# A change to a kernel

A Trainium2 kernel in raw Bass. Each change is traced through the code before it is run; then its result is given, and at the end why.

## The inputs

From the reference program:

~~~python
D_MODEL = 1024
BATCH = 1
SEQ = 256
DEPTH = 2
CHUNK = 64
N_MIXERS = 2
N_A_LAYERS = (DEPTH + 1) // 2
N_B_LAYERS = DEPTH // 2
EPS = 1e-6
RET_HEADS = 4
RET_QK_DIM = D_MODEL // RET_HEADS
RET_V_DIM = 2 * RET_QK_DIM
RET_V_WIDTH = RET_HEADS * RET_V_DIM
RET_IN_WIDTH = 2 * D_MODEL + 2 * RET_V_WIDTH
ROPE_BASE = 10000.0
SGU_BLOCK = 128
SGU_GROUPS = 8
SGU_FFN = 6 * D_MODEL
SGU_HALF = SGU_FFN // 2
SGU_GROUP_DIM = SGU_HALF // SGU_GROUPS
PEER_HEADS = 8
PEER_NKEYS = 128
PEER_EXPERTS = PEER_NKEYS * PEER_NKEYS
PEER_KEY_DIM = 256
PEER_HALF = PEER_KEY_DIM // 2
PEER_TOPK = 16
PEER_TOKEN_BLOCK = 128
DEPTH_2 = 1
MEM_LEN = 256
ATT_WIDTH = D_MODEL // 2
HEAD_DIM = 64
N_ATT_HEADS = ATT_WIDTH // HEAD_DIM
CONV_WIDTH = D_MODEL - ATT_WIDTH
CONV_K = 3
DILATED_PATTERNS = ((128, 1), (512, 4), (2048, 16))
N_MEM_HEADS = 4
MEM_HEAD_DIM = D_MODEL // N_MEM_HEADS
D_FF = 4 * D_MODEL
NORM_EPS = 1e-6
NEG_INF = -1e30
IN_COLS = 3 * ATT_WIDTH + 3 * CONV_WIDTH
def setup_inputs(seed=0):
    out = dict(first_inputs(seed))
    for name, value in second_inputs(seed + 1).items():
        if name != "x":
            out[name + "_2"] = value
    return out
def setup_inputs(seed=0):
    import zlib
    import numpy as np
    out = dict(_drawn_inputs(seed))
    spreads = {}
    factors = {'sgu_b_in': 4.619,
     'sgu_ln_g': 4.043,
     'sgu_ln_b': 7.774,
     'g_mix_2': 3.757,
     'g_attn_out_2': 8.0,
     'g_conv_out_2': 8.0,
     'g_xattn_2': 8.0,
     'g_mem_2': 8.0,
     'g_mlp_2': 4.993,
     'g_final_2': 2.736}
    for name, (base, spread) in spreads.items():
        noise = np.random.default_rng([zlib.crc32(name.encode()), seed]).standard_normal(out[name].shape)
        drawn = base * np.exp(spread * noise) if base else spread * noise
        out[name] = __import__('jax').numpy.asarray(drawn.astype(out[name].dtype))
    for name, factor in factors.items():
        out[name] = (out[name] * factor).astype(out[name].dtype)
    return out
~~~

## The kernel

This version passes the check below. Parts that the changes do not touch are left out, as marked.

~~~python
import collections
from contextlib import ExitStack
import numpy as np
import concourse.bass as bass
from concourse import mybir
F32 = mybir.dt.float32
F32R = mybir.dt.float32r
BF16 = mybir.dt.bfloat16
I32 = mybir.dt.int32
U32 = mybir.dt.uint32
ALU = mybir.AluOpType
ACT = mybir.ActivationFunctionType
AX_X = mybir.AxisListType.X
P = 128
D = 1024
S = 256
TT = S // P
KD = D // P
EPS = 1e-6
CHUNK = 64
RET_HEADS = 4
# ... lines 22 to 32 left out
HEADS = 8
# ... lines 34 to 40 left out
BK = 4
# ... lines 42 to 63 left out
ALL = [(t, g) for t in range(TT) for g in range(2)]
# ... lines 65 to 77 left out
def pick_slots():
    opened = 2 * [{0: (0, 1, 2, 3, 4, 8, 6, 7), OPEN_AT: (5,)}]
    at, before, held = [], [], {}
# ... lines 81 to 92 left out
MODS = [(0, 1), (0, 0), (1, 0), (1, 1), (0, 2), (0, 3), (0, 4), (0, 5), (1, 2), (1, 3), (1, 4), (1, 5)]
# ... lines 94 to 97 left out
def ada_places():
    place, before, held = [], [], {}
# ... lines 100 to 118 left out
    out += [("o_mem", c) for c in range(2)] + [("up", c) for c in range(8)] + [("down", c) for c in range(2)]
    return numbered(out)
def small_in_order():
    def turned(n):
# ... lines 123 to 129 stand in the diff
        out += [("scores", l, c, t) for c in range(4) for t in range(TT)] + mods(7 + 4 * l)
        if l == 1:
            out += turned(6)
        if l == 0:
            out += turned(2) + mods(8, 9)
            out += [("mixed", b) for b in range(CU // 2)] + mods(10)
# ... lines 136 to 143 left out
def two_blocks(nc, w, out):
    MATS = matrices(w)
    blocks, first_block_of = [], {}
# ... lines 147 to 151 left out
        for n, kb in sorted(places, key=lambda place: place[1]) if inner > 1 else places:
            blocks.append(ap[n, kb].rearrange("p (k n) -> p k n", k=BK))
    SUM = sums_in_order()
    SMALL = small_in_order()
# ... lines 156 to 158 left out
    for (name, _, kt, ns) in MATS:
# ... lines 160 to 178 left out
    ADA_AT, ADA_BEFORE = ada_places()
    with ExitStack() as ctx:
        def sb(name, shape, dt=F32):
            return ctx.enter_context(nc.sbuf_tensor(name, shape, dt))
        def sem(name):
            return ctx.enter_context(nc.semaphore(name))
# ... lines 185 to 199 left out
        ones = sb("ones", [P, P])
        junk_base = (nc.sbuf_base + 31) // 32 * 32
        junk = sb("junk", [P, D], BF16)
        ss = sb("ss", [P, TT])
        ms = sb("ms", [P, TT])
        eps = sb("eps", [P, 2])
        root = sb("root", [P, TT])
        rstd = sb("rstd", [P, TT])
        hp = [sb("head_even", [P, 8]), sb("head_odd", [P, 8])]
# ... lines 209 to 220 stand in the diff
        r_qT, r_kT = at("r_qT", 4096, KD, S), at("r_kT", 6144, KD, S)
        r_ygT = (at("r_yg_high", 4096, 16, S, dt=F32R), at("r_yg_low", 8192, 16, S, dt=F32R))
        r_v, r_h, r_g = at("r_v", 8192, TT, 2048), at("r_h", 4096, TT, D), at("r_g", 12288, TT, 2048)
        r_sT, r_decay = at("r_sT", 16384, RET_HEADS, 384), at("r_decay", 17920, RET_HEADS, 384)
# ... lines 225 to 227 left out
        early_raw = [at("early_scores", 6144, BK, BN), nc.alloc_sbuf_tensor_at("early_mod", [P, BK, BN], F32, offset=mod_base + 12288)[:]]
# ... lines 229 to 269 left out
        part, ss_last = ms, hp[1][:, 0:TT]
        final_gain, mix_gain, x_gain, f_gain, out_gain = gain[:, 0, :], mod[:, 1, 1, :], gain[:, 1, :], gain[:, 0, :], gain[:, 1, :]
        pair = [ctx.enter_context(nc.psum_tensor(f"pair{i}", [P, 2, 512], F32)) for i in range(3)]
# ... lines 273 to 275 left out
        t_high = sem("t_high")
        w_used = sem("w_used")
        sum_ready = sem("sum_ready")
        sum_taken = [sem(f"sum_taken{i}") for i in range(3)]
        small_ready = sem("small_ready")
        small_taken = [sem(f"small_taken{i}") for i in range(2)]
        x_in, c_in, cst_in, bias_in = sem("x_in"), sem("c_in"), sem("cst_in"), sem("bias_in")
        rope_in, decay_in = sem("rope_in"), sem("decay_in")
        gain_in = [sem("gain_in0"), sem("gain_in1")]
        mix_gain_in, half_ready, x_half = sem("mix_gain_in"), sem("half_ready"), sem("x_half")
        head_ready, head_taken = sem("head_ready"), sem("head_taken")
# ... lines 287 to 293 stand in the diff
        mod_gain_in, mod_gain_used = sem("mod_gain_in"), sem("mod_gain_used")
        kv_ready, kv_taken, mem_gain_in = sem("kv_ready"), sem("kv_taken"), sem("mem_gain_in")
        rope_ang, rope_raw, rope_ready = sem("rope_ang"), sem("rope_raw"), sem("rope_ready")
        scores_ready = sem("scores_ready")
# ... lines 298 to 318 left out
        def own(eng, step):
            count, pending = [0], {}
            def did(ins, signal=step, value=None):
                if signal is step:
                    count[0] += 1
                    value = count[0]
                ins.then_inc(signal, 1)
                pending[signal.name] = (signal, value)
            def settle():
                for signal, value in pending.values():
                    eng.wait_ge(signal, value)
                pending.clear()
            return did, settle
        def wait_block_free(eng, old):
            if old in ends_sum:
                which, value = ends_sum[old]
                eng.wait_ge(kv_ready if which == "kv" else sum_ready, value)
            else:
                eng.wait_ge(w_used, old + 1 - sum(e <= old for e in ends_sum))
# ... lines 338 to 342 left out
        def taken_small(name):
            i = SMALL[name]
            return small_taken[i % 2], i // 2 + 1
        def sum_of(name):
            return pair[SUM[name] % 3]
        def small_of(name):
            return small[SMALL[name] % 2]
# ... lines 350 to 371 left out
        for j in range(len(ADA_AT)):
            ahead = 3 if j < 6 * KD else 2
            start = R - 1 if j < 6 * KD else first_block_of[("sgu_v", 6)] + 3
            loaded_after[max(start, taken_after[j - ahead] + 2 if j >= ahead else 0)].append(j)
        behind_rows = {first_block_of[("sgu_v", 6)] + 2: TT * PICKS, first_block_of[("w_in", 2)] + 2: 2 * TT * PICKS}
        def load_ada(eng, j):
            (l, part), k, old = MODS[2 + j // KD], j % KD, ADA_BEFORE[j]
# ... lines 379 to 385 stand in the diff
                eng.wait_ge(scores_ready, RET_HEADS)
            eng.dma_start(ada_rows[ADA_AT[j]], w["ada_w"][l, k * P:(k + 1) * P, part * D:(part + 1) * D]).then_inc(ada_landed[j][0], 16)
        def mod_of(v):
            l, part = MODS[v]
            return mod[:, part // 3, part % 3, :]
        def norm_count(n, t):
            return TT * NORM[n] + t + 1
        def h_count(n, t, g):
            return 2 * TT * NORM[n] + (2 * g + t if n in BY_HALVES else 2 * t + g) + 1
        def half(g):
            return slice(g * 512, (g + 1) * 512)
        def wait_mod(eng, v):
            for half in range(2):
                eng.wait_ge(*taken_small(("mod", v, half)))
        block = ctx.enter_context(nc.Block())
        bc = lambda ap, shape: ap.broadcast_to(shape)
# ... lines 402 to 409 stand in the diff
            for i in range(limit):
                if raw_before[i] is not None:
                    wait_block_free(sp, raw_before[i])
                if i in early:
                    l = query_first.index(i - 4 - early[i] + R)
                    if early[i] == R:
                        sp.wait_ge(sum_ready, SUM[("sgu_out", 1) if l else ("ret_out", 1)] + 1)
                    else:
                        sp.wait_ge(h_ready, h_count(1 + 2 * l, 1, 1))
# ... lines 419 to 424 stand in the diff
                    load_ada(sp, j)
            for t in range(TT):
                sp.wait_ge(out_ready, t + 1)
                sp.dma_start(out[0, t * P:(t + 1) * P, :], f_out[:, t, :]).then_inc(out_done, 16)
            sp.wait_ge(out_done, 16 * TT)
        @block.gpsimd
        def _(pool):
            def load_gain(dst, row, signal):
                pool.dma_start(dst, bc(row.rearrange("(a d) -> a d", a=1), [P, D])).then_inc(signal, 16)
            def gathers(l):
                for s in range(TT * PICKS):
# ... lines 436 to 439 left out
                    if s == OPEN_AT:
                        pool.wait_ge(small_ready, SMALL[("scores", l, 3, TT - 1)] + 1)
# ... lines 442 to 450 left out
                    if s == 6:
                        pool.wait_ge(sum_ready, SUM[("query", l, 1)] + 1)
# ... lines 453 to 478 left out
            def load_gain_and_bias(v):
                l, part = MODS[v]
# ... lines 481 to 516 left out
        def _(pe):
# ... lines 518 to 521 left out
            def open_small(name):
                i = SMALL[name]
                if i >= 2:
                    pe.wait_ge(small_taken[i % 2], i // 2)
            def split(i):
                pe.wait_ge(w_low, i + 1)
                return ring_high[:, high_at[i]], raw_lows[raw_at[i]]
            def tile_of(lhs, k, t):
                return lhs[:, t, k, :] if len(lhs.shape) == 4 else lhs[:, k, t * P:(t + 1) * P]
            def tile_product(acc, mat, n, step, kb, lhs, t, first, last):
                high, low = split(block_of(mat, n, step))
                for k in range(BK):
                    kk = kb * BK + k
# ... lines 535 to 539 left out
            def rows_product(name, mat, n, lhs, kt, before=None, apart=0):
# ... lines 541 to 545 left out
                for step in range(len(order) - apart):
# ... lines 547 to 550 left out
                    mm.then_inc(sum_ready if step == end else w_used, 1)
                for t in range(TT if apart else 0):
                    for step in range(len(order) - apart, len(order)):
# ... lines 554 to 556 left out
                        if t == TT - 1:
                            mm.then_inc(sum_ready if step == end else w_used, 1)
                    if t == 0:
                        mm.then_inc(half_ready, 1)
            def columns_product(name, mat, n, rhs, kt=KD, before=None, parts=None, during=None, tiles=range(4)):
                parts = range(kt // BK) if parts is None else parts
                if 0 in parts and 0 in tiles:
                    open_sum(name)
                acc = sum_of(name)
                for kb in parts:
# ... lines 567 to 569 left out
                    high, low = split(i)
                    for nt in tiles:
                        if during and kb == parts[0]:
                            during(nt)
                        for k in range(BK):
                            kk = kb * BK + k
                            n_tile = slice(nt * P, (nt + 1) * P)
                            for j, (a, b) in enumerate(((high, rhs[0]), (high, rhs[1]), (low, rhs[0]))):
                                mm = nc.tensor.matmul(acc[:, nt // 2, nt % 2 * S:(nt % 2 + 1) * S], a[:, k, n_tile], b[:, kk, :],
                                                      start=(kk == 0 and nt % 2 == 0 and j == 0), stop=(kk == kt - 1 and j == 2),
# ... lines 580 to 601 stand in the diff
                for half in range(2):
                    name = ("mod", v, half)
                    open_small(name)
# ... lines 605 to 615 stand in the diff
                open_small(name)
                for _ in range(count):
                    nc.tensor.matmul(small_of(name)[:, :].rearrange("p (a b) -> p a b", b=P), ident[:],
                                     ones[:].unsqueeze(1).broadcast_to([P, 4, P]), start=True, stop=True)
            def keep_warm(name, count):
                open_sum(name)
                for _ in range(count):
                    nc.tensor.matmul(sum_of(name)[:, 0, :].rearrange("p (a b) -> p a b", b=P), ident[:],
                                     ones[:].unsqueeze(1).broadcast_to([P, 4, P]), start=True, stop=True)
            def turn_group(n, h, t, g):
# ... lines 626 to 631 left out
                mm.then_inc(small_ready, 1)
            def turn_rows(n, h, tiles=range(TT)):
                if TT - 1 in tiles:
                    keep_running(("hT", n, tiles[0], 0), FILL.get(n, 0))
# ... lines 636 to 638 left out
            def first_tile(n, name, mat, c, step):
                if step == 0:
                    open_sum(name)
                    for g in range(2):
                        pe.wait_ge(*taken_small(("hT", n, 0, g)))
                tile_product(sum_of(name), mat, c, step, step, hT, 0, step == 0, step == 1)
            def second_tile(n, name, mat, c):
                for step in range(2):
                    pe.wait_ge(*taken_small(("hT", n, 1, step)))
                    tile_product(sum_of(name), mat, c, step, step, hT, 1, step == 0, step == 1).then_inc(sum_ready if step else w_used, 1)
# ... lines 649 to 653 left out
            def parts_of_hT(n):
                def wait(kb):
                    for t in range(TT):
                        pe.wait_ge(*taken_small(("hT", n, t, kb)))
                return wait
            def wait_hT(n):
                for t in range(TT):
# ... lines 661 to 668 stand in the diff
                        sum_mod(SUM_BEFORE[c])
                    rows_product(("ret_in", c), ("ret_in",), c, hT, KD)
                for h in range(RET_HEADS):
                    name = ("ret_s", h)
                    pe.wait_ge(*taken_sum(("ret_in", h // 2)))
                    pe.wait_ge(*taken_sum(("ret_in", 2 + h // 2)))
# ... lines 675 to 682 left out
                    mm.then_inc(small_ready, 1)
                for h in range(RET_HEADS):
# ... lines 685 to 688 left out
                    pe.wait_ge(*taken_sum(("ret_in", 4 + h)))
                    open_sum(name)
                    acc = sum_of(name)
# ... lines 692 to 694 left out
                    nc.tensor.matmul(acc[:, 1, :], r_sT[:, h, S:S + P], vh[:, 1, :], start=False, stop=True)\
                        .then_inc(sum_ready, 1)
                    if h == RET_HEADS - 2:
                        keep_running(("ygT", 0), 5)
                def turn_head(h):
                    pe.wait_ge(yg_ready, h + 1)
                    for b in (2 * h, 2 * h + 1):
# ... lines 702 to 706 left out
                        mm.then_inc(small_ready, 1)
                def next_head(kb):
                    if kb + 1 < RET_HEADS:
                        turn_head(kb + 1)
                    for b in (2 * kb, 2 * kb + 1):
                        pe.wait_ge(*taken_small(("ygT", b)))
# ... lines 713 to 715 left out
            def peer(l):
# ... lines 717 to 721 left out
                def head_product(l, head):
# ... lines 723 to 725 left out
                    for kb in range(2):
                        for t in range(TT):
                            pe.wait_ge(*taken_small(("hT", n, t, kb)))
                        high, low = split(first_block_of[mat + (0,)] + kb)
                        for nt in (2 * head, 2 * head + 1):
                            for k in range(BK):
                                kk = kb * BK + k
                                n_tile = slice(nt * P, (nt + 1) * P)
                                for j, (a, b) in enumerate(((high, hT[0]), (high, hT[1]), (low, hT[0]))):
                                    mm = nc.tensor.matmul(sum_of(name)[:, head, nt % 2 * S:(nt % 2 + 1) * S], a[:, k, n_tile], b[:, kk, :],
                                                          start=(kk == 0 and nt % 2 == 0 and j == 0), stop=(kk == KD - 1 and j == 2),
                                                          skip_group_check=True)
# ... lines 738 to 772 left out
                def between(s):
                    if s == 2:
                        scores(1)
                    if s in range(2, 34, 2):
                        c, kb, nt = 2 + (s - 2) // 16, (s - 2) // 8 % 2, (s - 2) // 2 % 4
# ... lines 778 to 799 left out
                for i in range(UNITS):
# ... lines 801 to 804 left out
                    acc = sum_of(name)
# ... lines 806 to 822 left out
            def memory_block(c, kb):
# ... lines 824 to 829 left out
                acc = pair[kv_pair]
                high, low = split(first_block_of[("mem_kv", c)] + kb)
                for k in range(BK):
                    kk = kb * BK + k
                    if c < 2:
                        for nt in range(4):
                            n_tile = slice(nt * P, (nt + 1) * P)
                            for j, (a, b) in enumerate(((high, hT[0]), (high, hT[1]), (low, hT[0]))):
                                mm = nc.tensor.matmul(acc[:, nt // 2, nt % 2 * S:(nt % 2 + 1) * S], a[:, k, n_tile], b[:, kk, :],
                                                      start=(kk == 0 and nt % 2 == 0 and j == 0), stop=(kk == KD - 1 and j == 2),
                                                      skip_group_check=True)
# ... lines 841 to 968 left out
            def memory():
                def scores(h):
                    name = ("matt", h)
                    open_sum(name)
                    acc = sum_of(name)
# ... lines 974 to 977 left out
                    mm.then_inc(sum_ready, 1)
# ... lines 979 to 981 left out
                def attend(h):
                    pe.wait_ge(*taken_small(("mattT", h)))
# ... lines 984 to 990 left out
                    mm.then_inc(small_ready, 1)
                def later_heads(kb):
# ... lines 993 to 998 left out
                    for h in (2, 3):
                        pe.wait_ge(*taken_small(("matto", h)))
# ... lines 1001 to 1012 left out
                for h in range(2):
                    pe.wait_ge(*taken_small(("matto", h)))
# ... lines 1015 to 1020 left out
            def mlp():
                for c in range(8):
                    columns_product(("up", c), ("up",), c, hT, before=parts_of_hT(8), during=None if c else turn_late(8, b_h))
                for c in range(2):
                    rows_product(("down", c), ("down",), c, f_a, 32, lambda kb: pe.wait_ge(a_low, kb + 1), apart=2 * c)
            pe.wait_ge(ones_ready, 2)
            pe.wait_ge(cst_in, 16)
# ... lines 1028 to 1034 stand in the diff
            peer(1)
            hybrid()
            memory()
            mlp()
        @block.vector
        def _(dve):
# ... lines 1041 to 1044 left out
            def lows(upto):
                while split_blocks[0] <= upto:
                    i = split_blocks[0]
                    dve.wait_ge(w_high, i + 1)
                    did(V.tensor_tensor(raw_lows[raw_at[i]], raws[raw_at[i]], ring_high[:, high_at[i]].bitcast(F32), ALU.subtract),
                        w_low, i + 1)
                    split_blocks[0] += 1
            lowered = [0]
            def low_of(dst, high, full, name=None, signal=(dve_step, None)):
                lowered[0] += 1
                dve.wait_ge(t_high, lowered[0])
                did(V.tensor_tensor(dst, full, high.bitcast(F32), ALU.subtract), *(taken_small(name) if name else signal))
# ... lines 1057 to 1062 left out
            def adas(count):
                for j in range(ada_done[0], ada_done[0] + count):
                    v, k = 2 + j // KD, j % KD
                    rows = ada_rows[ADA_AT[j]]
# ... lines 1067 to 1071 left out
                    if k == KD - 1 and v > 2:
                        dve.wait_ge(small_ready, SMALL[("mod", v - 1, 1)] + 1)
# ... lines 1074 to 1081 left out
            def scale_row(v):
                scaled[0] += 1
                dve.wait_ge(mod_gain_in, 16 * scaled[0])
                for half in range(2):
                    name, part = ("mod", v, half), slice(half * 512, (half + 1) * 512)
                    dve.wait_ge(small_ready, SMALL[name] + 1)
# ... lines 1088 to 1115 left out
            def finish_tile(n, t, h, shift):
                if n in (1, 3) and t == 1:
                    lows_hT(n, ((0, 0), (0, 1)))
                dve.wait_ge(root_ready, norm_count(n, t))
# ... lines 1120 to 1124 left out
            def first_half_scaled(h, scale):
                dve.sem_inc(x_half, 1)
                did(V.tensor_tensor(h[:, :, 0:512], x[:, :, 0:512], bc(scale[:, 0:512].unsqueeze(1), [P, TT, 512]), ALU.mult))
            def wait_tile(name, t):
                if t == 0:
                    dve.wait_ge(half_ready, {("ret_out", 1): 1, ("sgu_out", 1): 2, ("down", 1): 3}[name])
                else:
                    dve.wait_ge(sum_ready, SUM[name] + 1)
            def last_product_and_norm(n, name, tmp, gate, h, scale, shift, shift_mod):
                wait_mod(dve, shift_mod)
                for t in range(TT):
# ... lines 1136 to 1142 left out
                    dve.sem_inc(x_ready, 1)
# ... lines 1144 to 1148 left out
            def product_by_halves(n, name, g, scale):
                dve.wait_ge(sum_ready, SUM[name] + 1)
# ... lines 1151 to 1157 left out
                if g:
                    settle()
                    dve.sem_inc(x_ready, TT)
            def add_product(name, c, tmp, gate=None):
                dve.wait_ge(sum_ready, SUM[name] + 1)
                acc = sum_of(name)
# ... lines 1164 to 1166 left out
                else:
                    did(V.tensor_tensor(tmp, acc[:, :, :], bc(gate[:, c * 512:(c + 1) * 512].unsqueeze(1), [P, TT, 512]), ALU.mult),
                        *taken_sum(name))
                    settle()
                    did(V.tensor_tensor(xc, xc, tmp, ALU.add))
                settle()
            def first_modulations():
# ... lines 1174 to 1214 stand in the diff
                did(V.tensor_copy(r_ang, r_pos))
                settle()
                did(V.tensor_scalar(r_ang, r_ang, col[:, 48:49], None, ALU.mult))
                settle()
# ... lines 1219 to 1231 left out
            def rotate(c):
                name = ("ret_in", c)
                dve.wait_ge(sum_ready, SUM[name] + 1)
                acc = sum_of(name)
# ... lines 1236 to 1247 left out
                did(V.tensor_tensor(d[:, :, 0, :], d[:, :, 0, :], ta, ALU.subtract))
                did(V.tensor_tensor(d[:, :, 1, :], d[:, :, 1, :], tb, ALU.add), rope_ready, c + 1)
                settle()
            def retention():
                for c in range(12):
                    if c == 9:
                        scale_row(3)
# ... lines 1255 to 1260 stand in the diff
                for h in range(RET_HEADS):
                    name = ("ret_s", h)
                    dve.wait_ge(small_ready, SMALL[name] + 1)
                    did(V.tensor_tensor(r_sT[:, h, :], small_of(name)[:, 0:384], r_decay[:, h, :], ALU.mult),
                        *taken_small(name))
                    settle()
                    dve.sem_inc(scores_ready, 1)
# ... lines 1268 to 1273 left out
                for h in range(RET_HEADS):
# ... lines 1275 to 1279 left out
                    dve.wait_ge(*taken_sum(("ret_in", 8 + h)))
# ... lines 1281 to 1287 left out
                    dve.sem_inc(yg_ready, 1)
# ... lines 1289 to 1292 left out
                first = first_block_of[("ret_out", 0)]
# ... lines 1294 to 1303 left out
            def choose(l, i, step):
# ... lines 1305 to 1308 left out
                rows = [p_s[:, h // 2, t, h % 2 * 256 + p * P:h % 2 * 256 + (p + 1) * P] for p in range(2)]
                eqs = [p_eq[:, p, :].rearrange("p (a b) -> p a b", b=TOPK) for p in range(2)]
                chose_before()
                if step == 0:
                    dve.wait_ge(*taken_small(("scores", l, h // 2, t)))
# ... lines 1314 to 1420 left out
            def peer(l):
                n = 1 + 2 * l
                lows_hT(n, ((1, 0), (1, 1)))
                first = query_first[l]
# ... lines 1425 to 1522 left out
            def us_low(b):
                high = s_us[0][:, 2 * b:2 * b + 2, :].rearrange("p f (t i) -> p t f i", i=P)
# ... lines 1525 to 1595 left out
            def hybrid():
                def att_max(b):
                    name, stat = ("att", b), b_stat[:, b % 2]
                    dve.wait_ge(sum_ready, SUM[name] + 1)
                    for t in range(TT):
                        part, keys = slice(t * P, t * P + (t + 1) * P), (t + 1) * P
# ... lines 1602 to 1785 left out
        def _(act):
            did, settle = own(act, act_step)
            A = nc.scalar
            split_blocks = [0]
            def highs(upto):
                while split_blocks[0] <= upto:
                    i = split_blocks[0]
                    if high_before[i] is not None:
                        wait_block_free(act, high_before[i])
                    act.wait_ge(w_in[raw_at[i]], 16 * raw_count[i])
                    did(A.activation(ring_high[:, high_at[i]], raws[raw_at[i]], ACT.Copy), w_high, i + 1)
                    split_blocks[0] += 1
            raised = [0]
# ... lines 1799 to 1821 left out
            def last_half_root(n, t):
                one = slice(t, t + 1)
                act.wait_ge(x_ready, norm_count(n, t))
                square(x[:, t, 512:D], ss_last[:, one])
                did(A.activation(root[:, one], ss_last[:, one], ACT.Sqrt, scale=1.0 / D, bias=part[:, one]), root_ready, norm_count(n, t))
            def tile_root(n, t):
                one = slice(t, t + 1)
                root_table()
                act.wait_ge(x_ready, norm_count(n, t))
# ... lines 1831 to 1850 left out
            def take_hT(n, groups=ALL):
                for t, g in groups:
                    name = ("hT", n, t, g)
                    act.wait_ge(small_ready, SMALL[name] + 1)
                    high_of(hT_high[:, 4 * g:4 * g + 4, t * P:(t + 1) * P],
                            small_of(name)[:, :].rearrange("p (k t) -> p k t", t=P))
            def take_small(name, dst, src):
                act.wait_ge(small_ready, SMALL[name] + 1)
                did(A.activation(dst, src, ACT.Copy), *taken_small(name))
            def take_sum(name, dst, func=ACT.Copy):
                act.wait_ge(sum_ready, SUM[name] + 1)
# ... lines 1862 to 1864 left out
            def take_mod(v):
                for half in range(2):
                    name = ("mod", v, half)
                    take_small(name, mod_of(v)[:, half * 512:(half + 1) * 512], small_of(name)[:, :])
            def retention():
                for c in range(4):
                    highs(block_after(("ret_in",), c))
                    if c == 0:
# ... lines 1873 to 1878 stand in the diff
                    if c == 2:
                        act.wait_ge(h_ready, h_count(0, 1, 1))
                        take_mod(2)
                    take_sum(("ret_in", 4 + c), r_v[:, :, c * 512:(c + 1) * 512])
                for c in range(4):
                    highs(block_after(("ret_in",), 8 + c))
# ... lines 1885 to 1887 left out
                def yg_high(h):
                    for b in (2 * h, 2 * h + 1):
                        act.wait_ge(small_ready, SMALL[("ygT", b)] + 1)
                        high_of(r_ygT[0][:, 2 * b:2 * b + 2, :].rearrange("p f t -> p (f t)"), small_of(("ygT", b))[:, :])
                for h in range(RET_HEADS):
                    act.wait_ge(sum_ready, SUM[("ret_y", h)] + 1)
# ... lines 1894 to 1918 left out
            def peer(l):
# ... lines 1920 to 1930 left out
                first = query_first[l]
# ... lines 1932 to 2084 left out
            def memory():
# ... lines 2086 to 2088 left out
                def exponentials(h):
# ... lines 2090 to 2092 left out
                    for t in range(TT):
                        did(A.activation(n_p[:, h % 2, t, :], sum_of(("matt", h))[:, t, 0:S], ACT.Exp, bias=hp[h % 2][:, 2 + t:3 + t],
                                         scale=rstd[:, t:t + 1], accum_out=hp[h % 2][:, 4 + t:5 + t]), e_ready, 2 * (HEADS + h) + t + 1)
                def turned_and_out(h):
                    for g in (h, h + 1):
                        take_small(("mattT", g), n_pT[:, g % 2, :, :].rearrange("p m t -> p (m t)"), small_of(("mattT", g))[:, :])
                    for g in (h, h + 1):
                        act.wait_ge(small_ready, SMALL[("matto", g)] + 1)
# ... lines 2101 to 2114 left out
            def mlp():
                take_hT(8, ((0, 1), (1, 1)))
                for c in range(8):
                    name = ("up", c)
                    highs(block_after(("up",), c))
                    if c == 0:
                        act.wait_ge(x_ready, norm_count(8, 1))
                        for t in range(TT):
                            square(x[:, t, :], ss[:, t:t + 1])
                        act.sem_inc(root_ready, TT)
                    act.wait_ge(sum_ready, SUM[name] + 1)
# ... lines 2126 to 2129 left out
                    act.sem_inc(relu_ready, 1)
# ... lines 2131 to 2146 left out
            act.sem_inc(root_ready, 1)
            act.dma_start(r_pos, bc(w["positions"], [P, S])).then_inc(rope_in, 16)
            act.wait_ge(rstd_ready, 1)
            for t, g in ALL:
                did(A.activation(r_h[:, t, half(g)], x[:, t, half(g)], ACT.Copy, scale=rstd[:, t:t + 1]), h_ready, h_count(0, t, g))
            for t, g in ALL:
# ... lines 2153 to 2165 stand in the diff
            peer(1)
            hybrid()
            memory()
            mlp()
# ... lines 2170 to 2221 left out
~~~

## The check

Each version is built for the chip and then run in the instruction-level simulator with its race detector on. The run must end, and the outputs must be finite and agree with the reference within bounds. A version can fail by a data race, a semaphore race, a deadlock, NaN or inf, wrong values, a read of memory that it has not written, or a refusal by the build. The simulator fills memory that was never written with NaN and refuses most reads of bytes that still belong to an earlier tile. The race detector takes semaphore waits and drains, with what follows from them, as order. Queue order serves between TensorE's matmuls and transposes, except in the row-tile case below; on another engine it does not order a compute instruction's write after an earlier compute instruction's read, whatever the distance. It also counts as data races, when nothing orders them, two engines on one PSUM bank and 32-partition quadrant, reads included; two matmuls from different row tiles of one tiling mode into one bank and quadrant; and two Pool instructions in which different Q7 cores both read or both write the same 16 partitions, the cores being counted from each operand's start partition. A wait on an engine's compute instruction covers its earlier compute instructions. Most reads of SBUF or PSUM bytes last written under another tensor's name are refused, padding included.

## Change 1, to the kernel above

~~~diff
--- before.py
+++ after.py
@@ -123,7 +123,7 @@
         return [("hT", n, t, g) for t, g in (sorted(ALL, key=lambda p: p[1]) if n in BY_HALVES else ALL)]
     def mods(*vs):
         return [("mod", v, half) for v in vs for half in range(2)]
-    out = turned(0) + [("first_mod", v) for v in range(2)] + mods(2, 3, 4) + [("ret_s", h) for h in range(RET_HEADS)] + mods(5) + [("ygT", b) for b in range(8)] + mods(6)
+    out = turned(0) + [("first_mod", v) for v in range(2)] + [("first_shift",)] + mods(2, 3, 4) + [("ret_s", h) for h in range(RET_HEADS)] + mods(5) + [("ygT", b) for b in range(8)] + mods(6)
     for l in range(2):
         hT = turned(1 + 2 * l)
         out += hT
@@ -209,12 +209,15 @@
         hs = hp[0]
         col = sb("col", [P, 89])
         first_cols = sb("first_cols", [P, 2, KD])
+        shift_parts = sb("shift_parts", [P, KD, 2], F32R)
+        first_fix = sb("first_fix", [P, 4])
         def at(name, offset, *shape, dt=F32):
             assert offset + int(np.prod(shape)) <= ARENA, name
             return nc.alloc_sbuf_tensor_at(name, [P, *shape], dt, offset=arena_base + 4 * offset)[:]
         hT_high, hT_low = at("hT_high", 0, KD, S, dt=F32R), at("hT_low", 2048, KD, S, dt=F32R)
         hT = (hT_high, hT_low)
-        first_rows = [at(f"first{k}", (8192 + 2048 * k) if k < 7 else 2048, 2, D) for k in range(KD)]
+        first_rows = [[at(f"first_scale{k}", (9216 + 2048 * k) if k < 7 else 3072, D) for k in range(KD)],
+                      [at(f"first_shift{k}", (8192 + 2048 * k) if k < 7 else 24576, D) for k in range(KD)]]
         ada_rows = {a: mod[:, a[1] // 3, a[1] % 3, :] if a[0] == "mod" else at(f"ada{a[1]}", a[1], D) for a in sorted(set(ADA_AT))}
         mod_gain, bias_row = gain[:, 0, :], gain[:, 1, :]
         r_xT, r_full = at("r_xT", 6144, KD, S), at("r_full", 4096, KD, S)
@@ -287,7 +290,8 @@
         final_rows, final_sq, final_ms, final_root = sem("final_rows"), sem("final_sq"), sem("final_ms"), sem("final_root")
         c_ready, ones_ready = sem("c_ready"), sem("ones_ready")
         x_ready, root_ready, h_ready = sem("x_ready"), sem("root_ready"), sem("h_ready")
-        first_in = [sem(f"first_in{k}") for k in range(KD)]
+        first_in = [[sem(f"first_in{v}_{k}") for k in range(KD)] for v in range(2)]
+        first_shift_ready, unshifted_used = sem("first_shift_ready"), sem("unshifted_used")
         first_used, rstd_ready, first_cols_ready, first_low = sem("first_used"), sem("rstd_ready"), sem("first_cols_ready"), sem("first_low")
         ada_in = {a: sem(f"ada_in_{a[0]}{a[1]}") for a in ada_rows}
         ada_used, bias_zero = sem("ada_used"), sem("bias_zero")
@@ -379,7 +383,7 @@
             if old is not None:
                 eng.wait_ge(ada_used, old + (1 if old % KD == KD - 1 else 2))
             if j == 0:
-                eng.wait_ge(first_used, KD + 1)
+                eng.wait_ge(first_used, 2 * KD)
             if ADA_AT[j] == ("arena", 21504) and j // KD == 9:
                 eng.wait_ge(v_ready, TT)
             if ADA_AT[j] == ("arena", 17920) and old is None:
@@ -402,8 +406,10 @@
         @block.sync
         def _(sp):
             sp.dma_start(col[:], w["cols"]).then_inc(c_in, 16)
+            def load_first(v, k):
+                sp.dma_start(first_rows[v][k], w["ada_w"][0, k * P:(k + 1) * P, (1 - v) * D:(2 - v) * D]).then_inc(first_in[v][k], 16)
             for k in range(KD):
-                sp.dma_start(first_rows[k].rearrange("p a d -> p (a d)"), w["ada_w"][0, k * P:(k + 1) * P, 0:2 * D]).then_inc(first_in[k], 16)
+                load_first(0, k)
                 if k == 1:
                     sp.dma_start(x[:], w["x"][0].rearrange("(t p) d -> p t d", p=P)).then_inc(x_in, 16)
                     sp.dma_start(ident[:], w["ident"]).then_inc(cst_in, 16)
@@ -419,6 +425,9 @@
                 if i in behind_rows:
                     sp.wait_ge(dot_ready, behind_rows[i])
                 sp.dma_start(raws[raw_at[i]], blocks[i]).then_inc(w_in[raw_at[i]], 16)
+                if i == 1:
+                    for k in range(KD):
+                        load_first(1, k)
                 for j in loaded_after[i]:
                     if j == 6 * KD:
                         sp.wait_ge(x_ready, norm_count(2, 1))
@@ -580,22 +589,41 @@
                                                       skip_group_check=True)
                     if tiles[-1] == 3:
                         mm.then_inc(sum_ready if kb == kt // BK - 1 else w_used, 1)
-            def first_columns_product():
-                name = ("ret_in", 0)
+            def first_columns_product(c):
+                name = ("ret_in", c)
                 open_sum(name)
                 acc = sum_of(name)
                 for kb in range(2):
                     high, low = split(first_block_of[name] + kb)
                     for k in range(BK):
                         kk = kb * BK + k
-                        pe.wait_ge(first_low, kk + 1)
+                        pe.wait_ge(first_low, c * KD + kk + 1)
                         for nt in range(4):
                             n_tile = slice(nt * P, (nt + 1) * P)
                             for j, (a, b) in enumerate(((high, hT[0]), (high, hT[1]), (low, hT[0]))):
                                 mm = nc.tensor.matmul(acc[:, nt // 2, nt % 2 * S:(nt % 2 + 1) * S], a[:, k, n_tile], b[:, kk, :],
                                                       start=(kk == 0 and nt % 2 == 0 and j == 0), stop=(kk == KD - 1 and j == 2),
                                                       skip_group_check=True)
-                    mm.then_inc(sum_ready if kb else w_used, 1)
+                    if c:
+                        mm.then_inc(sum_ready if kb else w_used, 1)
+                    elif kb:
+                        mm.then_inc(unshifted_used, 1)
+            def shift_products():
+                name = ("first_shift",)
+                pe.wait_ge(first_shift_ready, 2)
+                open_small(name)
+                for kb in range(2):
+                    high, low = split(first_block_of[("ret_in", 0)] + kb)
+                    for nt in range(4):
+                        n_tile = slice(nt * P, (nt + 1) * P)
+                        for k in range(BK):
+                            kk = kb * BK + k
+                            for j, part in enumerate((high, low)):
+                                mm = nc.tensor.matmul(small_of(name)[:, 2 * nt:2 * nt + 2], part[:, k, n_tile], shift_parts[:, kk, :],
+                                                      start=(kk == 0 and nt == 0 and j == 0), stop=(kk == KD - 1 and j == 1), skip_group_check=True)
+                    mm.then_inc(small_ready if kb else w_used, 1)
+                pe.wait_ge(small_ready, SMALL[name] + 1)
+                pe.sem_inc(sum_ready, 1)
             def sum_mod(v):
                 pe.wait_ge(ada_used, (v - 1) * KD)
                 rows = summed(v)
@@ -605,11 +633,11 @@
                     nc.tensor.matmul(small_of(name)[:, :], ones[:], rows[:, half * 512:(half + 1) * 512],
                                      start=True, stop=True).then_inc(small_ready, 1)
             def sum_first_columns(v):
-                pe.wait_ge(first_used, KD + v)
+                pe.wait_ge(first_used, KD * (v + 1))
                 name = ("first_mod", v)
                 open_small(name)
                 for f in range(KD):
-                    mm = nc.tensor.matmul(small_of(name)[:, f:f + 1], first_rows[KD - 1][:, 1 - v, f * P:(f + 1) * P], ones[:, 0:1],
+                    mm = nc.tensor.matmul(small_of(name)[:, f:f + 1], first_rows[v][KD - 1][:, f * P:(f + 1) * P], ones[:, 0:1],
                                           start=True, stop=True)
                 mm.then_inc(small_ready, 1)
             def keep_running(name, count):
@@ -661,8 +689,13 @@
                     for g in range(2):
                         pe.wait_ge(*taken_small(("hT", n, t, g)))
             def retention():
-                first_columns_product()
-                for c in range(1, 4):
+                first_columns_product(0)
+                keep_running(("first_mod", 1), 3)
+                sum_first_columns(1)
+                keep_running(("first_shift",), 2)
+                shift_products()
+                first_columns_product(1)
+                for c in range(2, 4):
                     columns_product(("ret_in", c), ("ret_in",), c, hT)
                 for c in range(4, 12):
                     if c in SUM_BEFORE:
@@ -1028,7 +1061,6 @@
             turn_rows(0, r_h)
             keep_running(("first_mod", 0), 4)
             sum_first_columns(0)
-            sum_first_columns(1)
             retention()
             peer(0)
             sgu()
@@ -1174,41 +1206,67 @@
                 bias, row_gain = col[:, 65:81].rearrange("p (a k) -> p a k", k=KD), col[:, 81:89]
                 dve.wait_ge(c_ready, 1)
                 did(V.tensor_scalar(bias[:, 1, :], bias[:, 1, :], 1.0, None, ALU.add))
-                for k in range(KD):
-                    rows, before = [first_rows[i].rearrange("p a d -> p (a d)") for i in (k, k - 1)]
-                    dve.wait_ge(first_in[k], 16)
-                    if k == 0:
-                        did(V.tensor_scalar(rows, rows, col[:, 0:1], None, ALU.mult), first_used, 1)
-                        continue
-                    dve.wait_ge(first_used, k)
-                    if k < KD - 1:
-                        did(V.scalar_tensor_tensor(out=rows, in0=rows, scalar=col[:, k:k + 1], in1=before, op0=ALU.mult, op1=ALU.add),
-                            first_used, k + 1)
-                    if k == 3:
-                        dve.sem_inc(x_ready, TT)
-                        dve.wait_ge(root_ready, norm_count(0, 1))
-                        did(V.reciprocal(rstd[:], root[:]), rstd_ready, 1)
-                for v in range(2):
-                    rows = first_rows[KD - 1][:, 1 - v, :]
-                    did(V.scalar_tensor_tensor(out=rows, in0=rows, scalar=col[:, KD - 1:KD], in1=first_rows[KD - 2][:, 1 - v, :],
-                                               op0=ALU.mult, op1=ALU.add), first_used, KD + v)
-                settle()
-                for v in range(2):
+                def accumulate(v):
+                    for k in range(KD):
+                        rows, done = first_rows[v][k], v * KD + k
+                        dve.wait_ge(first_in[v][k], 16)
+                        if k == 0:
+                            did(V.tensor_scalar(rows, rows, col[:, 0:1], None, ALU.mult), first_used, done + 1)
+                        else:
+                            dve.wait_ge(first_used, done)
+                            did(V.scalar_tensor_tensor(out=rows, in0=rows, scalar=col[:, k:k + 1], in1=first_rows[v][k - 1], op0=ALU.mult, op1=ALU.add),
+                                first_used, done + 1)
+                        if v == 0 and k == 3:
+                            dve.sem_inc(x_ready, TT)
+                            dve.wait_ge(root_ready, norm_count(0, 1))
+                            did(V.reciprocal(rstd[:], root[:]), rstd_ready, 1)
+                def columns_of(v):
                     name = ("first_mod", v)
                     dve.wait_ge(small_ready, SMALL[name] + 1)
                     did(V.tensor_tensor(first_cols[:, v, :], small_of(name)[:, 0:KD], bias[:, 1 - v, :], ALU.add), *taken_small(name))
                     settle()
                     if v == 0:
                         did(V.tensor_tensor(first_cols[:, 0, :], first_cols[:, 0, :], row_gain, ALU.mult))
-                settle()
-                dve.sem_inc(first_cols_ready, 1)
+                        settle()
+                    dve.sem_inc(first_cols_ready, 1)
+                accumulate(0)
+                columns_of(0)
                 lows(0)
+                for p in ALL:
+                    dve.wait_ge(*taken_small(("hT", 0, *p)))
                 for k in range(KD):
-                    did(V.tensor_scalar(r_full[:, k, :], r_xT[:, k, :], first_cols[:, 0, k:k + 1], first_cols[:, 1, k:k + 1], ALU.mult, ALU.add))
+                    did(V.tensor_scalar(r_full[:, k, :], r_xT[:, k, :], first_cols[:, 0, k:k + 1], None, ALU.mult))
                     settle()
                     low_of(hT_low[:, k, :], hT_high[:, k, :], r_full[:, k, :], signal=(first_low, k + 1))
                     if k == BK - 1:
                         lows(1)
+                settle()
+                accumulate(1)
+                columns_of(1)
+                did(V.tensor_copy(shift_parts[:, :, 0], first_cols[:, 1, :]), first_shift_ready, 1)
+                settle()
+                did(V.tensor_tensor(shift_parts[:, :, 1], first_cols[:, 1, :], shift_parts[:, :, 0].bitcast(F32), ALU.subtract), first_shift_ready, 2)
+                dve.wait_ge(unshifted_used, 1)
+                for k in range(KD):
+                    did(V.tensor_scalar(r_full[:, k, :], r_xT[:, k, :], first_cols[:, 0, k:k + 1], first_cols[:, 1, k:k + 1], ALU.mult, ALU.add))
+                    settle()
+                    low_of(hT_low[:, k, :], hT_high[:, k, :], r_full[:, k, :], signal=(first_low, KD + k + 1))
+                    if k == BK - 1:
+                        lows(2)
+            def add_first_shift():
+                name = ("first_shift",)
+                acc = sum_of(("ret_in", 0))
+                dve.wait_ge(small_ready, SMALL[name] + 1)
+                parts = small_of(name)[:, 0:8].rearrange("p (n e) -> p n e", e=2)
+                did(V.tensor_copy(first_fix[:], parts[:, :, 0]))
+                settle()
+                did(V.tensor_tensor(first_fix[:], first_fix[:], parts[:, :, 1], ALU.add), *taken_small(name))
+                settle()
+                dve.wait_ge(sum_ready, SUM[("ret_in", 0)] + 1)
+                for nt in range(4):
+                    q = acc[:, nt // 2, nt % 2 * S:(nt % 2 + 1) * S]
+                    did(V.tensor_scalar(q, q, first_fix[:, nt:nt + 1], None, ALU.add))
+                settle()
             def rotary_tables():
                 dve.wait_ge(rope_in, 16)
                 dve.wait_ge(c_in, 16)
@@ -1255,6 +1313,7 @@
                     lows_and_adas(2 * c + 2, (0, 0) if c == 0 else (1, 1) if c < 4 else (1, 2) if c < 10 else (2, 2) if c < 11 else (2, 1))
                     if c == 0:
                         rotary_tables()
+                        add_first_shift()
                     if c < 4:
                         rotate(c)
                 dve.wait_ge(decay_in, 16)
@@ -1873,6 +1932,7 @@
                         act.wait_ge(rope_ang, 1)
                         did(A.activation(r_sin, r_ang, ACT.Sin), rope_raw, 1)
                         did(A.activation(r_cos, r_ang, ACT.Sin, scale=0.5), rope_raw, 2)
+                        act.wait_ge(first_used, 2 * KD)
                         act.dma_start(r_decay, w["decay"].rearrange("h p i -> p h i")).then_inc(decay_in, 16)
                 for c in range(4):
                     highs(block_after(("ret_in",), 4 + c))
@@ -2153,13 +2213,21 @@
                 name = ("hT", 0, t, g)
                 take_small(name, r_xT[:, 4 * g:4 * g + 4, t * P:(t + 1) * P], small_of(name)[:, :].rearrange("p (k t) -> p k t", t=P))
             highs(0)
+            settle()
             act.wait_ge(first_cols_ready, 1)
+            for k in range(KD):
+                raised[0] += 1
+                did(A.activation(hT_high[:, k, :], r_xT[:, k, :], ACT.Copy, scale=first_cols[:, 0, k:k + 1]), t_high, raised[0])
+                if k == BK - 1:
+                    highs(1)
+            act.wait_ge(first_cols_ready, 2)
+            act.wait_ge(unshifted_used, 1)
             for k in range(KD):
                 raised[0] += 1
                 did(A.activation(hT_high[:, k, :], r_xT[:, k, :], ACT.Identity, scale=first_cols[:, 0, k:k + 1], bias=first_cols[:, 1, k:k + 1]),
                     t_high, raised[0])
                 if k == BK - 1:
-                    highs(1)
+                    highs(2)
             retention()
             peer(0)
             sgu()
~~~

### Trace

1. Hunks in order.
- `small_in_order`: `("first_shift",)` becomes index 6, and later small names move up one, swapping the two small PSUM banks.
- Buffers: `shift_parts` (64 B per partition) and `first_fix` (16 B) are new. `first_rows` is split into scale rows (9216+2048k, then 3072) and shift rows (8192+2048k, then 24576), 1024 words each.
- Semaphores: `first_in` grows from 8 to 16; `first_shift_ready` and `unshifted_used` are new. The first ada load waits for `first_used` 16.
- SP: scale rows load first; shift rows load after block 1.
- PE: `first_columns_product(c)`, `shift_products`, and a later `sum_first_columns(1)`.
- DVE: two accumulations, two hT passes, `add_first_shift`.
- ACT: two hT passes, `highs(2)`, and a wait before the `r_decay` DMA.

2. Small counts. hT takes 0..3, `first_mod` 4 and 5, `first_shift` 6, mod 2 takes 7 and 8. `open_small` for 6 waits `small_taken[0]` >= 3, given by `columns_of(0)`. Index 7 waits `small_taken[1]` >= 3, given by `columns_of(1)`. Index 8 waits `small_taken[0]` >= 4, given by the second instruction of `add_first_shift`. Does any count get two possible sources? DVE's third increment of bank 0 follows `small_ready` 5, whose PE writer had waited for count 2, so the increments are chained. The printed users take bank and count from the name, so the parity swap closes.

3. `accumulate(0)`. k=0 signals 1; k=1 waits 1 and signals 2; k=3 signals 4, then computes rstd; k=7 waits 7 and signals 8. PE waits `KD * (v + 1)` = 8 before reading row 7. The v=1 trips signal 9..16, with k=1 waiting 9 and k=7 waiting 15. PE waits 16. The unsettled `bias + 1.0` is covered: it precedes `first_used` 8 on DVE, and `columns_of(0)` runs after PE has waited on 8 and signalled.

4. Arena bytes in the first pass. Scale row 7 occupies words 3072..4095, inside `hT_low` (2048..4095). Does DVE overwrite it too early? PE's column sums of that row signal `small_ready`, and `columns_of(0)` waits there before the first `low_of`. `hT_low` is written again under its own name before PE reads it. `r_full` (4096..6143) lies over `r_h`; the new `dve.wait_ge(*taken_small(("hT", 0, *p)))` for all four groups orders PE's transposes of `r_h` before it, and orders ACT's `r_xT` writes as well. ACT's own read of `r_xT` follows the new `settle()`.

5. Pass one. ACT writes `hT_high` k and raises `t_high` 1..8. DVE waits 1..8 and signals `first_low` 1..8. PE waits `c * KD + kk + 1` = 1..8. At k=3 ACT runs `highs(1)` and DVE `lows(1)`, so PE's `split(1)` can finish; nothing there waits on PE's second half. PE then raises `unshifted_used`.

6. Pass two overwrites hT. ACT waits `first_cols_ready` 2, which follows DVE's settle, and therefore all DVE readings of `hT_high` and the first eight `t_high`. It also waits `unshifted_used` 1, which covers PE. DVE waits `unshifted_used` before writing `hT_low`. `t_high` and `first_low` run 9..16; PE with c=1 waits 9..16. Later columns use the finished hT. Both overwrites are ordered.

7. Weight release. `w_used` 1 is no longer raised in product 0. It comes from the last kb=0 matmul of `shift_products`, after both readings of block 0, and the Trainium skill's TensorE page states that matmuls complete in program order. Block 1 is released by `sum_ready` 1: `pe.wait_ge(small_ready, SMALL[name] + 1)` waits 7, then `pe.sem_inc(sum_ready, 1)`. A bare sequencer increment would not show completion, but this one follows a wait on the final matmul's own increment. Could `highs(2)` cycle with this? If its slot waits for block 0, PE needs only `first_shift_ready` 2 and blocks 0 and 1. DVE supplies all of that before its second loop, and `lows(2)` comes inside that loop. No cycle. Block 3 is still lowered at c=0, before `rotate(1)` asks for its sum.

8. Shift arithmetic. Each nt writes columns 2nt and 2nt+1; only kb=0, nt=0, k=0, j=0 has `start`. The PSUM page says that start clears the whole bank's bits, so nt=1 first overwrites and then accumulates. Trip kb=1, nt=3, k=3 has kk=7 and ends the sum. Weight high and low both multiply the shift's high and low parts, and DVE adds the two output columns. Input operands are SBUF F32R with two contiguous elements, output is fp32 PSUM: legal on the printed rules. `shift_parts` column 0 is settled before the subtraction reads it, and PE waits for signal 2.

9. `add_first_shift`. It waits `small_ready` 7, copies four values from step 2, settles, adds one PSUM and one SBUF operand, settles. Then it waits `sum_ready` 1 and updates pair 0 in place, 256 columns at a time, nt=0,1 in one bank and 2,3 in the other, then settles before `rotate(0)`. PE is meanwhile writing pair 1. Only one PSUM tensor input appears per instruction. Since product 0 used x·scale, adding Wᵀ·shift per feature restores the old result.

10. Other reuse. `r_decay` (17920..19455) overlaps scale 4 and shift 5; `act.wait_ge(first_used, 2 * KD)` covers their DVE uses, and PE reads only row 7. SP's first ada load waits for 16, already past its printed block loads 0 and 1 and the shift loads, so accumulation can reach 16.

11. Shift row 7 at 24576..25599 is new ground. Is it fenced from the next writer? PE reads it after `first_used` 16, while the ada fence is satisfied by that same value and does not cover PE's read. An ada row there among the first loads would race. The ada places, the rope tables' offsets and `ARENA` are in left-out lines; the printed places 17920 and 21504 do not touch it. No printed access collides. The extra ten semaphores likewise cannot be totalled from what is printed.

12. Weighing. No fault follows from the printed lines. The riskiest access whose ordering is visible is the second hT overwrite while product 0 may still read; `unshifted_used` closes it. The residue is the unprinted use of word 24576, where a data race would be the likely failure. The forecast is a pass.

Verdict before the run: it passes the check (chance of passing: 76 in 100).

### Result

The version passed the check.

## Why change 1 passed

A near version failed with a data race:

~~~text
RaceCondition: Single-core race (core 0)
READ(r_xT_75) without proper synchronization with prior op WRITE(r_xT_75) which is Activation instruction #14, but this READ is only synchronized with Activation instructions through #13.
Prior Instruction I-15357 : ACT Activation wait:S[small_ready]>=4 out=[dt.float32@r_xT_75_set+1152:[[2048, 128], [256, 4], [1, 128]]] in=[dt.float32@small1_set:[[512, 128], [1, 512]], 0, 1, 0] func=ActivationFunctionType.Copy  update:S[small_taken1]++1
[cut]
~~~

From that version to this one:

~~~diff
--- before.py
+++ after.py
@@ -1233,4 +1233,6 @@
                 columns_of(0)
                 lows(0)
+                for p in ALL:
+                    dve.wait_ge(*taken_small(("hT", 0, *p)))
                 for k in range(KD):
                     did(V.tensor_scalar(r_full[:, k, :], r_xT[:, k, :], first_cols[:, 0, k:k + 1], None, ALU.mult))
@@ -2212,4 +2214,5 @@
                 take_small(name, r_xT[:, 4 * g:4 * g + 4, t * P:(t + 1) * P], small_of(name)[:, :].rearrange("p (k t) -> p k t", t=P))
             highs(0)
+            settle()
             act.wait_ge(first_cols_ready, 1)
             for k in range(KD):
~~~

The easily broken place is the first read of `r_xT` in the new early pass. The near message names the write: the fourth hT copy, `wait:S[small_ready]>=4`, at offset 1152 = 4·256 + 128, hence k=4..7, t=1, raising `small_taken1`.

The reader is cut; it is likely ACT's own `hT_high` Activation at k=4. `act.wait_ge(first_cols_ready, 1)` reaches ACT's copies only through `first_mod` 0, whose PE `open_small` waits `small_taken[0]` >= 2, the third copy, #13. Before the change, `first_cols_ready` also came after `first_mod` 1, whose `open_small` waits `small_taken[1]` >= 2, the fourth copy. The change moved that product behind the first pass.

The new `settle()` waits for all pending ACT signals, so #14 is ordered. If the cut reader is ACT's own, as the printed waits indicate, the message shows the deciding rule: same-engine issue order did not order this read after the write. The Trainium skill's VectorE page likewise says that AWS's compiler treats a same-engine read-after-write as needing a semaphore.

The added DVE waits state the same order for DVE. On the printed code DVE also had it through `lows(0)`, which waits `w_high` 1, raised after #14, and through `t_high` before k=4. Either addition alone: not run.

On a chip. No chip run of this version is shown, and a pass in the simulator leaves that open.

The trace in hindsight. The forecast was right. Step 4 decided it: "ACT's own read of `r_xT` follows the new `settle()`", with DVE's waits for all four groups beside it. It gave the closing line but not the lost path through `first_mod` 1, and step 12 ranked the later `unshifted_used` overwrite as riskier.

The recount agrees: small index 6, `small_ready` 7, `first_used` 8 and 16, `r_decay` words 17920..19455 against scale row 4 and shift row 5. Step 11 rested on left-out lines for semaphore totals and for who next uses word 24576. The pass settles both, the second for the simulator only: the build accepted the semaphores and no race was reported there. Step 11 named that as a doubt, not a fault.

To carry over. When a product is moved later so that a consumer starts earlier, list which earlier writes the consumer was ordered after only through that product's bank-reuse wait, including writes by the consumer's own engine, and look for a direct wait on each.
